# A change to a kernel

A Trainium2 kernel in raw Bass. Each change is traced through the code before it is run; then its result is given, and at the end why.

## The inputs

From the reference program:

~~~python
D_MODEL = 1024
BATCH = 1
SEQ = 256
DEPTH = 1
ML_HEADS = 4
ML_HEAD_DIM = 256
ML_W = ML_HEADS * ML_HEAD_DIM
ML_CHUNK = 64
SC_W = D_MODEL
CONV_K = 3
SB_HEADS = 16
SB_HEAD_DIM = 64
SB_W = SB_HEADS * SB_HEAD_DIM
SB_BLOCK = 128
N_BRANCH = 3
D_FF = 4 * D_MODEL
EPS = 1e-6
SPLIT_SIZES = (ML_W, ML_W, ML_W, ML_W, ML_HEADS, ML_HEADS,
               SC_W, SC_W, SC_W,
               SB_W, SB_W, SB_W,
               D_MODEL, D_MODEL, D_MODEL)
N_IN = sum(SPLIT_SIZES)
LRU_WIDTH = D_MODEL // 4
LRU_BLOCKS = 4
LRU_BLOCK_W = LRU_WIDTH // LRU_BLOCKS
LRU_CONV = 4
LRU_C = 8.0
GLA_HEADS = 4
GLA_DV = (D_MODEL // 4) // GLA_HEADS
GLA_DK = GLA_DV // 2
GLA_GATE_RANK = 16
GLA_TAU = 16.0
GLA_CHUNK = 64
MOBA_HEADS = 8
MOBA_DH = (D_MODEL // 2) // MOBA_HEADS
MOBA_BLOCK = 256
MOBA_TOPK = 3
MOBA_Q_CHUNK = 128
REL_BUCKETS = 32
REL_MAX_DIST = 128
D_FF_2 = -(-8 * D_MODEL // (3 * 256)) * 256
GLA_QK_W = GLA_HEADS * GLA_DK
GLA_V_W = GLA_HEADS * GLA_DV
RMS_EPS = 1e-6
def setup_inputs(seed=0):
    out = dict(first_inputs(seed))
    for name, value in second_inputs(seed + 1).items():
        if name != "x":
            out[name + "_2"] = value
    return out
def setup_inputs(seed=0):
    import zlib
    import numpy as np
    out = dict(_drawn_inputs(seed))
    spreads = {}
    factors = {'ml_norm_g': 4.042,
     'post_mix_norm_2': 3.472,
     'pre_ffn_norm_2': 3.398,
     'post_ffn_norm_2': 17.692,
     'lru_conv_b_2': 2.773,
     'lru_ba_2': 64.0,
     'lru_bx_2': 58.444,
     'gla_gate_b_2': 8.0,
     'gla_norm_2': 5.184,
     'rel_bias_2': 2.998}
    for name, (base, spread) in spreads.items():
        noise = np.random.default_rng([zlib.crc32(name.encode()), seed]).standard_normal(out[name].shape)
        drawn = base * np.exp(spread * noise) if base else spread * noise
        out[name] = __import__('jax').numpy.asarray(drawn.astype(out[name].dtype))
    for name, factor in factors.items():
        out[name] = (out[name] * factor).astype(out[name].dtype)
    return out
~~~

## The kernel

This version passes the check below. Parts that the changes do not touch are left out, as marked.

~~~python
from contextlib import ExitStack
import concourse.bass as bass
import concourse.mybir as mybir
F32 = mybir.dt.float32
F32R = mybir.dt.float32r
ALU = mybir.AluOpType
ACT = mybir.ActivationFunctionType
AX = mybir.AxisListType
P = 128
T = 256
TT = T // P
D = 1024
KD = D // P
NG = 512
UK = 4
EPS = 1e-6
MASKED = -1e30
ML_H, ML_D = 4, 256
SB_H, SB_D = 16, 64
CONV_K = 3
D_FF = 4 * D
KF = D_FF // P
C_MLQ, C_MLK, C_MLV, C_MLO = 0, D, 2 * D, 3 * D
C_IF = 4 * D
C_SCB = C_IF + 2 * ML_H
# ... lines 26 to 31 stand in the diff
D_FF2 = 2816
KF2 = D_FF2 // P
GU = 256
C2_LRU = 0
C2_GQ = 2 * LRU_W
C2_GV = C2_GQ + 2 * GLA_H * GLA_DK
C2_GOUT = C2_GV + GLA_H * GLA_DV + GLA_RANK
C2_MQ = C2_GOUT + GLA_H * GLA_DV
C2_MK, C2_MV = C2_MQ + MB_H * MB_D, C2_MQ + 2 * MB_H * MB_D
BUCKETS = 32
ROOT_FLOOR = 2.0 ** -100
GELU_C = 2.0 * (2.0 / 3.141592653589793) ** 0.5
PIECES = ((0, 2 * P), (2 * P, NG), (NG, D))
LANDS, PARTS = 3, 3
K_ID, K_TRI, K_ONES, K_END = 0, P, 2 * P, 3 * P
# ... lines 47 to 55 left out
def plan_groups():
    g = []
    def halves(name, weight, col, act, form, k=KD):
        for j in range(2):
            g.append((f"{name}{j}", weight, [(col + j * NG, NG)], k, act, form))
    halves("sbq", "w_in", C_SBQ, "xT", "feat")
    halves("sbk", "w_in", C_SBK, "xT", "feat")
    halves("sbv", "w_in", C_SBV, "xT", "tok")
    halves("mlq", "w_in", C_MLQ, "xT", "feat")
    halves("mlk", "w_in", C_MLK, "xT", "feat")
    halves("mlv", "w_in", C_MLV, "xT", "tok")
# ... lines 67 to 70 left out
    for b, col in (("sb", C_GSB), ("ml", C_GML), ("sc", C_GSC)):
        for j in range(2):
            g.append((f"g{b}{j}", "w_in", [(col + j * NG, NG)], KD, "xT", "tok"))
            g.append((f"p{b}{j}", f"w_{b}_proj", [(j * NG, NG)], KD, f"y{b}T", "tok"))
    halves("out", "w_out", 0, "mT", "tok")
    for j in range(D_FF // NG):
        g.append((f"up{j}", "w_up", [(j * NG, NG)], KD, "xT", "feat"))
# ... lines 78 to 84 left out
    g.append(("mv", w2, [(C2_MV, NG)], KD, "xT", "tok"))
    g.append(("mqk1", w2, [(C2_MQ + 2 * P, 2 * P), (C2_MK + 2 * P, 2 * P)], KD, "xT", "feat"))
    halves("mix", "w_out_2", 0, "y2T", "tok")
# ... lines 88 to 95 left out
UNITS[_at:_at + 4] = [(G_AT[f"mix{j}"], k, m) for k, m in ((0, 4), (4, 2), (6, 2)) for j in range(2)]
# ... lines 97 to 103 left out
def readers(name):
    if name[:3] in ("mlo", "gsb", "gml", "gsc", "mix") or name[:2] in ("mv", "dn"):
# ... lines 106 to 127 left out
def build(nc, dram, out):
    ctx = ExitStack()
    def sb(name, shape, dt=F32, stack=None, side="left"):
        return (stack or ctx).enter_context(nc.sbuf_tensor(name, shape, dt, side=side))
    def sem(name):
        return ctx.enter_context(nc.semaphore(name))
    whi = sb("whi", [P, PARTS, UK, NG], F32R)
    wlo = sb("wlo", [P, PARTS, UK, NG], F32R)
    xT_hi = sb("xT_hi", [P, KD, T], F32R)
    xT_lo = sb("xT_lo", [P, KD, T], F32R)
    LC = LRU_W // P
    x_tok = sb("x_tok", [P, TT, D], side="right")
    tok = sb("tok", [P, TT, D], side="right")
    con = sb("con", [P, K_END], side="right")
    diag = sb("diag", [P, TT, P], side="right")
    rows = diag[:, 0, :]
    row = sb("row", [P, T], side="right")
    vecs = sb("vecs", [P, V_ROWS], side="right")
    squares = sb("squares", [P, 7, 2, TT], side="right")
    mean_sq = sb("mean_sq", [P, 7, TT], side="right")
# ... lines 148 to 153 stand in the diff
    negones = con[:, K_ONES:K_ONES + P]
    mix, area = ExitStack(), ExitStack()
    mlqT = sb("mlqT", [P, KD, T], stack=area)
    mlkT = sb("mlkT", [P, KD, T], stack=area)
    area.close()
    ymlT_hi = sb("ymlT_hi", [P, KD, T], F32R, stack=mix)
    ymlT_lo = sb("ymlT_lo", [P, KD, T], F32R, stack=mix)
    ysbT_hi = sb("ysbT_hi", [P, KD, T], F32R, stack=mix)
    ysbT_lo = sb("ysbT_lo", [P, KD, T], F32R, stack=mix)
    sel = sb("sel", [ML_H, ML_H * P], stack=area)
    i_row = sb("i_row", [ML_H, T], stack=area)
    f_row = sb("f_row", [ML_H, T], stack=area)
    e_row = sb("e_row", [ML_H, T], stack=area)
    one_row = sb("one_row", [ML_H, T], stack=area)
    negm_row = sb("negm_row", [ML_H, T], stack=area)
    bm_row = sb("bm_row", [ML_H, T], stack=area)
    early = ExitStack()
    hot = sb("hot", [BUCKETS + 1, 2 * T], stack=early)
    tab = sb("tab", [MB_H, 2 * T], stack=early)
    rel33 = sb("rel33", [BUCKETS + 1, MB_H], stack=early)
    w_if = sb("w_if", [P, KD, 2 * ML_H], stack=early)
    w_if_hi = sb("w_if_hi", [P, KD, 2, 8, ML_H], F32R, stack=early)
    w_if_lo = sb("w_if_lo", [P, KD, 2, 8, ML_H], F32R, stack=early)
    early.close()
    sbw_hi = sb("sbw_hi", [P, 2, 3 * P], F32R, stack=area)
    sbw_lo = sb("sbw_lo", [P, 2, 3 * P], F32R, stack=area)
    sums_r = sb("sums_r", [P, 2 * P], F32R, stack=area)
# ... lines 181 to 190 stand in the diff
    area.close()
    cT = sb("cT", [P, KD, T], stack=mix)
    zT = sb("zT", [P, KD, T + CONV_K - 1], stack=mix)
    conv = sb("conv", [P, 4, T], stack=mix)
    sb("pad0", [P, KD * T - KD * (CONV_K - 1) - 4 * T], stack=mix)
    mlo = sb("mlo", [P, TT, D], stack=mix)
    sbw = sb("sbw", [P, 2, 3 * P], stack=mix)
    sba = sb("sba", [P, 2, 3 * P], stack=mix)
    b_if = sb("b_if", [ML_H, 2], stack=mix)
    c_col = sb("c_col", [P, TT, ML_H], stack=mix)
    floor_col = sb("floor_col", [P, TT, ML_H], stack=mix)
    ml_den = sb("ml_den", [P, 4, TT], stack=mix)
    ml_sq = sb("ml_sq", [P, TT, ML_H], stack=mix)
    ml_ms = sb("ml_ms", [P, TT, ML_H], stack=mix)
    ml_rstd = sb("ml_rstd", [P, TT, ML_H], stack=mix)
    mix.close()
# ... lines 207 to 209 left out
    relu = sb("relu", [P, 2, 2 * NG], stack=ffn)
    relu2 = sb("relu2", [P, 2, 2 * NG], stack=ffn)
    gain_a = sb("gain_a", [P, D], stack=ffn)
    ffn.close()
    two = ExitStack()
    gain_b = sb("gain_b", [P, D], stack=two)
    a2T_hi = sb("a2T_hi", [P, KF2, T], F32R, stack=area)
    a2T_lo = sb("a2T_lo", [P, KF2, T], F32R, stack=area)
    sig2 = sb("sig2", [P, 2, 2 * T], stack=area)
    act2 = sb("act2", [P, 2, 2 * T], stack=area)
    up2 = sb("up2", [P, 2, 2 * T], stack=area)
    mixed = sb("mixed", [P, TT, D], stack=area)
    area.close()
# ... lines 223 to 252 left out
    acc = ctx.enter_context(nc.psum_tensor("acc", [P, 2, 2, NG], F32))
    M = [ctx.enter_context(nc.psum_tensor(f"m{i}", [P, NG], F32)) for i in range(4)]
    landed = [sem(f"landed{i}") for i in range(LANDS)]
    x_in = [sem(f"x_in{t}") for t in range(TT)]
    rows_in, con_in, small_in, gain_in, late_in = (
        sem(n) for n in ("rows_in", "con_in", "small_in", "gain_in", "late_in"))
    tab_out, copies_out, bias_in, stored = (sem(n) for n in ("tab_out", "copies_out", "bias_in", "stored"))
    half_hi, half_lo = sem("half_hi"), sem("half_lo")
    hi_ready, lo_ready, units_done = sem("hi_ready"), sem("lo_ready"), sem("units_done")
    read_act, read_dve = sem("read_act"), sem("read_dve")
    turned, turn_hi, turn_lo = sem("turned"), sem("turn_hi"), sem("turn_lo")
    sq_act, rstd_ready, factor_ready = sem("sq_act"), sem("rstd_ready"), sem("factor_ready")
    diag_ready, row_made, row_ready = sem("diag_ready"), sem("row_made"), sem("row_ready")
    bank_squared = sem("bank_squared")
    xg_ready, gained, x_part = sem("xg_ready"), sem("gained"), sem("x_part")
    norm_act, norm_dve = sem("norm_act"), sem("norm_dve")
# ... lines 269 to 275 stand in the diff
    cols_turned, c_ready, floor_ready = sem("cols_turned"), sem("c_ready"), sem("floor_ready")
    sums_ready, sb_hi, sb_lo = sem("sums_ready"), sem("sb_hi"), sem("sb_lo")
    sb_z, sb_log, sb_t, sb_tm, sb_r, sb_a, sb_am, sb_av, sb_y = (
        sem(n) for n in ("sb_z", "sb_log", "sb_t", "sb_tm", "sb_r", "sb_a", "sb_am", "sb_av", "sb_y"))
    sig_o = sem("sig_o")
    ml_s, ml_w, ml_wm, ml_p, ml_num, ml_y, ml_ss, ml_rs, yml_ready = (
        sem(n) for n in ("ml_s", "ml_w", "ml_wm", "ml_p", "ml_num", "ml_y", "ml_ss", "ml_rs", "yml_ready"))
    ysc_hi, ysc_lo = sem("ysc_hi"), sem("ysc_lo")
    a_hi, a_lo = sem("a_hi"), sem("a_lo")
    mb_s, mb_logit, mb_max_ready, mb_e, mb_pt, mb_p, mb_av, mb_y = (
        sem(n) for n in ("mb_s", "mb_logit", "mb_max_ready", "mb_e", "mb_pt", "mb_p", "mb_av", "mb_y"))
    g_sets, glr_turned, glr_ready, g_gate, g_ln, g_min, g_cum, g_exp, g_qk, g_at, g_atc, g_atm = (
        sem(n) for n in ("g_sets", "glr_turned", "glr_ready", "g_gate", "g_ln", "g_min", "g_cum", "g_exp",
                         "g_qk", "g_at", "g_atc", "g_atm"))
    kl_turned, kl_ready, g_kv, g_state, g_o, g_osq, g_oss, g_rs, g_y, g_sig = (
        sem(n) for n in ("kl_turned", "kl_ready", "g_kv", "g_state", "g_o", "g_osq", "g_oss", "g_rs", "g_y",
                         "g_sig"))
    l_conv, l_gates, l_sig, l_exp, l_m2, l_mult, l_y, l_hi, l_lo, l_gin, l_gel, l_lam, l_sp, l_spn = (
        sem(n) for n in ("l_conv", "l_gates", "l_sig", "l_exp", "l_m2", "l_mult", "l_y", "l_hi", "l_lo",
                         "l_gin", "l_gel", "l_lam", "l_sp", "l_spn"))
    gate2_ready, sig2_ready, act2_ready = sem("gate2_ready"), sem("sig2_ready"), sem("act2_ready")
    act2_hi, act2_lo = sem("act2_hi"), sem("act2_lo")
# ... lines 298 to 304 left out
    def _(sp):
        for t in range(TT):
            sp.dma_start(x_tok[:, t, :], dram["x"][t * P:(t + 1) * P, :]).then_inc(x_in[t], 16)
        sp.dma_start(con[:], dram["con"]).then_inc(con_in, 16)
        sp.dma_start(rows[0:V_ROWS, :], dram["vectors"]).then_inc(rows_in, 16)
        def load(u):
# ... lines 311 to 314 left out
            at = 0
            for i, (col, w) in enumerate(segs):
                src = weights[weight if isinstance(weight, str) else weight[i]]
                sp.dma_start(land[:, u % LANDS, 0:m, at:at + w],
                             src[k * P:(k + m) * P, col:col + w].rearrange("(k p) n -> p k n", p=P)
                             ).then_inc(landed[u % LANDS], 16)
                at += w
        for u in range(NU):
            load(u)
            if u == 1:
                sp.dma_start(w_if[:], dram["w_in"][:, C_IF:C_IF + 2 * ML_H].rearrange(
                    "(k p) n -> p k n", p=P)).then_inc(small_in, 16)
                sp.dma_start(b_if[:], dram["b_if"]).then_inc(small_in, 16)
                sp.dma_start(hot[:], dram["hot"]).then_inc(small_in, 16)
                sp.dma_start(sel[:], dram["sel"]).then_inc(small_in, 16)
                sp.dma_start(rel33[0:BUCKETS, :], dram["rel_bias_2"]).then_inc(small_in, 16)
# ... lines 331 to 336 left out
            if u == FIRST_U["up1"]:
                sp.wait_ge(turn_lo, TURN_AT["merged"] + 4)
                sp.wait_ge(turn_hi, TURN_AT["merged"] + 4)
                sp.dma_start(gain_a[:], dram["norm_final_g"].to_broadcast([P, D])).then_inc(gain_in, 16)
# ... lines 341 to 347 left out
            if u == B2 + 5:
                sp.dma_start(gain_b[:], dram["post_mix_norm_2"].to_broadcast([P, D])).then_inc(gain_in, 16)
# ... lines 350 to 357 left out
            if u == FIRST_U["dn0"]:
                sp.wait_ge(gained, 4)
                sp.dma_start(gain_b[:], dram["post_ffn_norm_2"].to_broadcast([P, D])).then_inc(gain_in, 16)
# ... lines 361 to 367 left out
    def _(pe):
        mm = nc.tensor.matmul
# ... lines 370 to 397 left out
        def product(u, between):
# ... lines 399 to 402 left out
            if k0 == 0 and n >= 2:
                for eng, seen in (("act", read_act), ("dve", read_dve)):
                    if eng in readers(GROUPS[n - 2][0]):
                        pe.wait_ge(seen, reads_before(n - 2, eng))
                if GROUPS[n - 2][0][:3] == "mix":
# ... lines 408 to 410 left out
            for k in range(m):
                if k == (m // 2 if u == 0 else 0):
                    pe.wait_ge(lo_ready, u + 1)
                first, end = k0 + k == 0, k0 + k == kk - 1
# ... lines 415 to 418 left out
                if form == "tok":
                    for t in range(TT):
                        to = acc[:, n % 2, t, 0:w]
                        ts = slice(t * P, (t + 1) * P)
                        mm(to, xh[:, k0 + k, ts], whi[:, s, k, 0:w], start=first, stop=False)
                        mm(to, xh[:, k0 + k, ts], wlo[:, s, k, 0:w], start=False, stop=False)
                        last = mm(to, xl[:, k0 + k, ts], whi[:, s, k, 0:w], start=False, stop=end)
                else:
                    for c in range(w // P):
                        to = acc[:, n % 2, c // 2, (c % 2) * T:(c % 2 + 1) * T]
                        cs = slice(c * P, (c + 1) * P)
                        mm(to, whi[:, s, k, cs], xh[:, k0 + k, :], start=first and c % 2 == 0, stop=False,
                           skip_group_check=True)
                        mm(to, whi[:, s, k, cs], xl[:, k0 + k, :], start=False, stop=False,
                           skip_group_check=True)
                        last = mm(to, wlo[:, s, k, cs], xh[:, k0 + k, :], start=False, stop=end,
# ... lines 435 to 449 left out
        def spread(i, stage):
            pe.wait_ge(diag_ready, i + 1)
            pe.wait_ge(turn_lo, TURN_AT[stage] + 4)
            for t in range(TT):
                last = mm(M[0][:, t * P:(t + 1) * P], negones, diag[:, t, :], start=True, stop=True)
            last.then_inc(row_made, 1)
        def sb_scores(h):
            if h == 0:
                pe.wait_ge(read_dve, reads_before(G_AT["sbv1"], "dve"))
# ... lines 459 to 467 left out
            mm(z[:, 0:T], sbkT[o:o + SB_D, c, 0:P], sbqT[o:o + SB_D, c, :], start=True, stop=True)
            mm(z[:, T:T + P], sbkT[o:o + SB_D, c, P:T], sbqT[o:o + SB_D, c, P:T], start=False, stop=True,
               skip_group_check=True).then_inc(sb_z, 1)
        def sb_remain(h):
# ... lines 472 to 475 left out
            for w in (sbw_hi[:, h % 2], sbw_lo[:, h % 2]):
                mm(z[:, 0:3 * P], sums_r[:, 0:P], w, start=False, stop=True, skip_group_check=True)
                last = mm(z[:, P:T], sums_r[:, P:], w[:, T:3 * P], start=False, stop=True, skip_group_check=True)
            last.then_inc(sb_r, 1)
        def sb_values(h):
            pe.wait_ge(sb_am, h + 1)
            o, a = M[h % 4][:, 3 * P:], sba[:, h % 2]
            v = slice(h * SB_D, (h + 1) * SB_D)
            for to, parts in ((o[:, 0:SB_D], ((0, 0),)), (o[:, SB_D:], ((P, 0), (T, 1)))):
                for at, t in parts:
                    last = mm(to, a[:, at:at + P], sbv[:, t, v], start=False, stop=True, skip_group_check=True)
            last.then_inc(sb_av, 1)
        def if_gates():
            pe.wait_ge(if_lo, 1)
            to = M[3][0:2 * 8 * ML_H, 0:T]
            for k in range(KD):
                hi, lo = (w[:, k].rearrange("p i r h -> p (i r h)") for w in (w_if_hi, w_if_lo))
                mm(to, hi, xT_hi[:, k, :], start=k == 0, stop=False)
                mm(to, hi, xT_lo[:, k, :], start=False, stop=False)
                last = mm(to, lo, xT_hi[:, k, :], start=False, stop=k == KD - 1)
            last.then_inc(if_done, 1)
        def if_cols():
            pe.wait_ge(scans_ready, 1)
            for i, row in enumerate((i_row, bm_row)):
                for t in range(TT):
                    at = (i * TT + t) * ML_H
                    last = nc.tensor.transpose(M[2][:, at:at + ML_H], row[:, t * P:(t + 1) * P],
                                               ident[0:ML_H, 0:ML_H])
            last.then_inc(cols_turned, 1)
        def ml_scores(h):
            s, b = M[2 * (h % 2)], M[2 * (h % 2) + 1]
            if h < 2:
                pe.wait_ge(sb_a, SB_H)
                pe.wait_ge(sb_y, SB_H)
                pe.wait_ge(read_dve, reads_before(G_AT["mlv1"], "dve"))
            else:
                pe.wait_ge(ml_y, h - 1)
            for i in range(2):
                c = 2 * h + i
# ... lines 515 to 532 stand in the diff
                pe.wait_ge(mb_max_ready, h - 1)
            half, c, o = h // 4, h % 4 // 2, MB_D * (h % 2)
            q, k = mbqk[o:o + MB_D, half, c, :], mbqk[o:o + MB_D, half, 2 + c, :]
            s = M[h % 2]
            mm(s[:, 0:P], q[:, 0:P], k[:, 0:P], start=True, stop=True)
            mm(s[:, P:3 * P], q[:, P:T], k, start=True, stop=True).then_inc(mb_s, 1)
        def mb_turn(h):
            pe.wait_ge(mb_e, h + 1)
            if h >= 1:
                pe.wait_ge(mb_p, h)
            for i in range(3):
                last = nc.tensor.transpose(M[2][:, i * P:(i + 1) * P], mbs[:, h % 3, i * P:(i + 1) * P],
                                           ident)
            last.then_inc(mb_pt, 1)
        def mb_values(h):
# ... lines 548 to 554 left out
            v = slice(h * MB_D, (h + 1) * MB_D)
            mm(o[:, 0:MB_D], p[:, 0:P], mbv[:, 0, v], start=True, stop=True)
            mm(o[:, MB_D:2 * MB_D], p[:, P:T], mbv[:, 0, v], start=True, stop=False)
            mm(o[:, MB_D:2 * MB_D], p[:, T:3 * P], mbv[:, 1, v], start=False, stop=True).then_inc(mb_av, 1)
        def gla_rank():
            pe.wait_ge(read_dve, reads_before(G_AT["gv"], "dve"))
# ... lines 561 to 564 left out
        def gla_gate():
            pe.wait_ge(late_in, LATE)
            pe.wait_ge(glr_ready, 1)
            mm(M[1][:, 0:T], gw2[:, :], glrT[:, :], start=True, stop=True).then_inc(g_gate, 1)
        def gla_scores():
            pe.wait_ge(g_qk, 3)
            for t in range(TT):
                ts = slice(t * P, (t + 1) * P)
                for h in range(GLA_H):
                    hs = slice(h * GLA_DK, (h + 1) * GLA_DK)
                    last = mm(M[h][:, ts], kd[hs, ts], qd[hs, ts], start=True, stop=True)
# ... lines 576 to 581 left out
        def gla_additions():
            pe.wait_ge(kl_ready, 1)
            for n in range(3):
                o, t = GLA_CHUNK * (n % 2), n // 2
                last = mm(M[n][:, 0:GD], kl_tok[o:o + GLA_CHUNK, t, :], gv[o:o + GLA_CHUNK, t, 0:GD],
                          start=True, stop=True)
            last.then_inc(g_kv, 1)
        def gla_values():
            pe.wait_ge(g_state, 1)
            pe.wait_ge(g_atm, 1)
            for t in range(TT):
                to = M[3][:, t * GD:(t + 1) * GD]
                for i in range(2):
                    n = 2 * t + i
                    o = GLA_CHUNK * i
                    mm(to[o:o + GLA_CHUNK, :], qd[:, n * GLA_CHUNK:(n + 1) * GLA_CHUNK], gstate[:, n, :],
                       start=True, stop=False, skip_group_check=True)
                for h in range(GLA_H):
                    hs = slice(h * GLA_DV, (h + 1) * GLA_DV)
                    last = mm(to[:, hs], gattn[:, h, t, :], gv[:, t, hs], start=False, stop=True,
                              skip_group_check=True)
            last.then_inc(g_o, 1)
        def lru_gates():
# ... lines 605 to 607 left out
            for i in range(2):
                for c in range(LC):
                    for b in range(2):
                        bs = slice(64 * b, 64 * b + 64)
                        last = mm(M[2 * i + b][bs, c * T:(c + 1) * T], wab[bs, i, c, :], lw[bs, 0, c, :],
# ... lines 613 to 628 left out
        def between(u, k):
            if (u, k) == (LAST_U["psc1"], 2):
                pe.wait_ge(read_dve, reads_before(G_AT["psc0"], "dve"))
                turn("merged", tok, half=0)
            if (u, k) == (FIRST_U["out0"], 2):
                pe.wait_ge(read_dve, reads_before(G_AT["psc1"], "dve"))
                turn("merged", tok, half=1)
            if (u, k) == (LAST_U["out1"], 2):
                pe.wait_ge(read_dve, reads_before(G_AT["out0"], "dve"))
                turn("h2", x_tok, half=0)
            if (u, k) == (FIRST_U["up0"], 2):
                pe.wait_ge(read_dve, reads_before(G_AT["out1"], "dve"))
# ... lines 641 to 677 left out
        for u in range(NU):
# ... lines 679 to 683 left out
            if u == 0:
                pe.wait_ge(small_in, 80)
                pe.wait_ge(pool_set, 1)
                pe.wait_ge(turn_lo, KD // 2)
                mm(M[1][0:MB_H, :], rel33[:, :], hot[:, :], start=True, stop=True).then_inc(tab_done, 1)
# ... lines 689 to 723 left out
    def _(act):
# ... lines 725 to 727 left out
        def link(ins):
            steps[0] += 1
            ins.then_inc(act_step, 1)
            act.wait_ge(act_step, steps[0])
# ... lines 732 to 740 left out
        def square(j, src, junk, halves):
            for t in range(TT):
                cols = slice(halves[0] * NG, (halves[-1] + 1) * NG)
                ins = activate(junk, src[:, t, cols], ACT.Square, scale=D ** -0.5,
# ... lines 745 to 782 left out
        def sb_weights(h):
# ... lines 784 to 786 left out
            activate(sba[:, h % 2], M[h % 4][:, 0:3 * P], ACT.Exp).then_inc(sb_a, 1)
        def ml_weights(h):
            act.wait_ge(ml_s, h + 1)
            act.wait_ge(c_ready, 1)
            b, w = M[2 * (h % 2) + 1], sba[:, h % 2]
            activate(w[:, 0:T], b[:, 0:T], ACT.Exp, bias=c_col[:, 0, h:h + 1])
            activate(w[:, T:3 * P], b[:, P:T], ACT.Exp, bias=c_col[:, 1, h:h + 1]).then_inc(ml_w, 1)
        def ml_squares(h):
            act.wait_ge(ml_y, h + 1)
            for t in range(TT):
                last = activate(sbw[:, t, 0:T], mlo[:, t, h * ML_D:(h + 1) * ML_D], ACT.Square,
# ... lines 798 to 836 left out
        def lru_sigmoids():
            act.wait_ge(l_gates, 1)
            for i, (at, name) in enumerate(((1, "lru_ba_2"), (2, "lru_bx_2"))):
                for c in range(LC):
                    for b in range(2):
                        bs = slice(64 * b, 64 * b + 64)
                        last = activate(lw[bs, at, c, :], M[2 * i + b][bs, c * T:(c + 1) * T], ACT.Sigmoid,
# ... lines 844 to 861 left out
        def moba_weights(at):
            if at in MB_AT and 2 <= MB_AT.index(at) < MB_H + 2:
                mb_weights(MB_AT.index(at) - 2)
        def moba_exps(at):
            if at in MB_AT and MB_AT.index(at) < MB_H:
                mb_exps(MB_AT.index(at))
        for t in range(TT):
            act.wait_ge(x_in[t], 16)
            square_sum = activate(tok[:, 0, :], x_tok[:, t, :], ACT.Square, scale=D ** -0.5,
# ... lines 871 to 884 left out
        for u in range(NU):
# ... lines 886 to 892 left out
            if u == FIRST_U["up0"]:
                turn_split("h2", xT_hi, half=1)
                square(1, x_tok, tok[:, 0, 0:NG], (1,))
            if u == B2:
                turn_split("h3", xT_hi, half=1)
                square(2, x_tok, relu[:, 0, 0:NG], (1,))
                square(3, tok, relu[:, 0, 0:NG], (1,))
            if u == FIRST_U["gu0"]:
# ... lines 901 to 903 left out
                square(5, x_tok, tok[:, 0, 0:NG], (0,))
                turn_split("h4", xT_hi, half=1)
                square(5, x_tok, tok[:, 0, 0:NG], (1,))
# ... lines 907 to 910 left out
            if u == 0:
                act.wait_ge(small_in, 80)
# ... lines 913 to 919 left out
            if u == LAST_U["out1"]:
                act.wait_ge(read_dve, reads_before(G_AT["out0"], "dve"))
                square(1, x_tok, tok[:, 0, 0:NG], (0,))
                turn_split("h2", xT_hi, half=0)
            if u == LAST_U["down0"] + 1:
                act.wait_ge(xg_ready, 1)
                square(2, x_tok, relu[:, 0, 0:NG], (0,))
                square(3, tok, relu[:, 0, 0:NG], (0,))
# ... lines 928 to 940 left out
            if i == 0:
                act.wait_ge(tab_out, 16)
                activate(sums_r[:, :], con[:, K_TRI:K_TRI + 2 * P], ACT.Copy).then_inc(sums_ready, 1)
# ... lines 944 to 946 left out
            if u - 1 in (LAST_U["mlo0"], LAST_U["mlo1"]):
                j = int(u - 1 > LAST_U["mlo0"])
                product_done(f"mlo{j}")
                activate(mlo[:, :, j * NG:(j + 1) * NG], acc[:, G_AT[f"mlo{j}"] % 2], ACT.Exp,
# ... lines 951 to 961 left out
            if ends and name[:3] in ("gsb", "gml", "gsc"):
                product_done(name)
                if name != "gsb0":
                    act.wait_ge(read_dve, reads_before(n - 1, "dve"))
                activate(gate[:], acc[:, n % 2], ACT.Sigmoid).then_inc(read_act, 1)
# ... lines 967 to 970 left out
            if ends and name[:3] == "scb":
                j = int(name[3])
                act.wait_ge(read_dve, reads_before(n, "dve"))
                activate(yscT_hi[:, 4 * j:4 * j + 4, :], conv[:], ACT.Copy).then_inc(ysc_hi, 1)
            if ends and name[:2] == "up":
                j = int(name[2:])
                act.wait_ge(read_dve, reads_before(n, "dve"))
# ... lines 978 to 996 left out
            if u == B2 + 10:
                act.wait_ge(read_dve, reads_before(G_AT["gout"], "dve"))
# ... lines 999 to 1009 left out
            if ends and name == "mv":
                product_done(name)
                for t in range(TT):
                    last = activate(mbv[:, t, :], acc[:, n % 2, t, :], ACT.Copy, scale=factor3[:, t:t + 1])
                last.then_inc(read_act, 1)
            if ends and name[:3] == "mix" or ends and name[:2] == "dn":
                half = int(name[-1])
                first = 0 if name[:3] == "mix" else 4
                product_done(name)
                for t in reversed(range(TT)):
                    if t == 0:
                        act.wait_ge(gained, first + 2 * half + 1)
                    ins = activate(tok[:, t, 0:NG], acc[:, n % 2, t, :], ACT.Square, scale=D ** -0.5,
                                   accum_out=squares[:, 4 if first == 0 else 6, half, t:t + 1])
# ... lines 1024 to 1035 left out
    def _(dve):
        v = nc.vector
        steps = [0]
        def link(ins):
            steps[0] += 1
            ins.then_inc(dve_step, 1)
            dve.wait_ge(dve_step, steps[0])
        def split(u):
# ... lines 1044 to 1049 left out
            v.tensor_tensor(wlo[:, u % PARTS, 0:m, 0:w], land[:, u % LANDS, 0:m, 0:w],
                            whi[:, u % PARTS, 0:m, 0:w].bitcast(F32), ALU.subtract).then_inc(lo_ready, 1)
# ... lines 1052 to 1068 left out
        def turn_split(stage, hi, lo, k_to=0, bank=0, half=None):
            _, kk, gain = [s for s in TURNS if s[0] == stage][0]
            for b in range(kk // 2) if half is None else (2 * half, 2 * half + 1):
                dve.wait_ge(turn_hi, TURN_AT[stage] + b + 1)
                ks = slice(k_to + 2 * b, k_to + 2 * b + 2)
                if gain is None:
                    last = v.tensor_tensor(lo[:, ks, :], M[bank + b][:, :].rearrange("p (k t) -> p k t", k=2),
                                           hi[:, ks, :].bitcast(F32), ALU.subtract)
                else:
                    for i in range(2):
                        g, k = V_AT[gain] + 2 * b + i, k_to + 2 * b + i
                        last = v.scalar_tensor_tensor(out=lo[:, k, :], in0=M[bank + b][:, i * T:(i + 1) * T],
                                                      scalar=vecs[:, g:g + 1], in1=hi[:, k, :].bitcast(F32),
                                                      op0=ALU.mult, op1=ALU.subtract)
# ... lines 1083 to 1090 left out
        def sb_rest(h):
            dve.wait_ge(sb_hi, h + 1)
            v.tensor_tensor(sbw_lo[:, h % 2], sbw[:, h % 2], sbw_hi[:, h % 2].bitcast(F32),
                            ALU.subtract).then_inc(sb_lo, 1)
        def sb_result(h):
            dve.wait_ge(sb_av, h + 1)
            v.tensor_copy(tok[:, :, h * SB_D:(h + 1) * SB_D],
                          M[h % 4][:, 3 * P:].rearrange("p (t d) -> p t d", t=TT)).then_inc(sb_y, 1)
        def ml_products(h):
            dve.wait_ge(ml_wm, h + 1)
            w = sba[:, h % 2]
            v.tensor_tensor(w, M[2 * (h % 2)][:, 0:3 * P], w, ALU.mult).then_inc(ml_p, 1)
        def ml_result(h):
# ... lines 1104 to 1118 stand in the diff
            dve.wait_ge(read_act, reads_before(G_AT[f"mlo{j}"], "act"))
            o = mlo[:, t, j * NG:(j + 1) * NG]
            link(v.tensor_scalar(o, o, 1.0, None, ALU.add))
            link(v.reciprocal(o, o))
        def conv_taps(j):
            for tap in reversed(range(CONV_K)):
                for i in range(4):
                    k = 4 * j + i
                    w = vecs[:, V_AT["conv_w"] + tap * KD + k:V_AT["conv_w"] + tap * KD + k + 1]
                    z = zT[:, k, tap:tap + T]
                    if tap == CONV_K - 1:
                        last = v.tensor_scalar(conv[:, i, :], z, w, None, ALU.mult)
                    else:
# ... lines 1132 to 1155 left out
        def gla_cumulative():
# ... lines 1157 to 1159 left out
            link(v.tensor_tensor(gla[:, 1], gla[:, 1], gla[:, 0], ALU.subtract))
# ... lines 1161 to 1165 left out
            v.tensor_tensor(gla[:, 2].rearrange("p (n c) -> p n c", c=GLA_CHUNK), last, cum,
                            ALU.subtract).then_inc(g_cum, 1)
        def gla_scaled():
            dve.wait_ge(g_exp, 4)
            dve.wait_ge(read_dve, reads_before(G_AT["gqk"], "dve"))
# ... lines 1171 to 1177 left out
        def gla_states():
            dve.wait_ge(g_kv, 1)
            for n in range(3):
                for h in range(GLA_H):
                    ps = slice(h * GLA_DK, (h + 1) * GLA_DK)
                    vs = slice(h * GLA_DV, (h + 1) * GLA_DV)
# ... lines 1184 to 1217 left out
        def lru_conv():
            dve.wait_ge(g_sets, 1)
            dve.wait_ge(read_dve, reads_before(G_AT["lru"], "dve"))
# ... lines 1221 to 1255 left out
        def lru_rest():
            dve.wait_ge(l_hi, 1)
            v.tensor_tensor(y2T_lo[:, 0:LC, :], lw[:, 7], y2T_hi[:, 0:LC, :].bitcast(F32),
                            ALU.subtract).then_inc(l_lo, 1)
        def moba_steps(of):
            for at in of:
                if at in MB_AT:
                    i = MB_AT.index(at)
# ... lines 1264 to 1267 left out
        def relu_rest(name):
            j = int(name[2:])
            dve.wait_ge(a_hi, j + 1)
            v.tensor_tensor(aT_lo[:, 4 * j:4 * j + 4, :].rearrange("p a b -> p (a b)"), relu2[:, j % 2, :],
                            aT_hi[:, 4 * j:4 * j + 4, :].rearrange("p a b -> p (a b)").bitcast(F32),
                            ALU.subtract).then_inc(a_lo, 1)
        def act2_rest(name):
            j = int(name[2:])
            dve.wait_ge(act2_hi, j + 1)
            v.tensor_tensor(a2T_lo[:, 2 * j:2 * j + 2, :].rearrange("p a b -> p (a b)"), act2[:, j % 2, :],
                            a2T_hi[:, 2 * j:2 * j + 2, :].rearrange("p a b -> p (a b)").bitcast(F32),
                            ALU.subtract).then_inc(act2_lo, 1)
# ... lines 1280 to 1293 left out
        v.tensor_tensor(wlo[:, 0, 0:UK // 2, :], land[:, 0, 0:UK // 2, :], whi[:, 0, 0:UK // 2, :].bitcast(F32),
                        ALU.subtract).then_inc(half_lo, 1)
# ... lines 1296 to 1298 left out
        v.tensor_tensor(wlo[:, 0, UK // 2:, :], land[:, 0, UK // 2:, :], whi[:, 0, UK // 2:, :].bitcast(F32),
                        ALU.subtract).then_inc(lo_ready, 1)
        turn_split("x", xT_hi, xT_lo, half=1)
        split(1)
        for u in range(NU):
# ... lines 1304 to 1306 left out
            flat = acc[:, n % 2].rearrange("p a b -> p (a b)")
# ... lines 1308 to 1334 left out
            if u == 0:
                dve.wait_ge(if_hi, 1)
                v.tensor_tensor(w_if_lo[:].rearrange("p k i r h -> p (k i) r h"),
# ... lines 1338 to 1340 left out
                                ALU.subtract).then_inc(if_lo, 1)
# ... lines 1342 to 1353 left out
            if u - 1 in [LAST_U[f"up{i}"] for i in range(D_FF // NG)]:
# ... lines 1355 to 1363 left out
            if u == U_IF + 4:
                dve.wait_ge(e_ready, 1)
                link(v.scalar_tensor_tensor(out=f_row[:, :], in0=f_row[:, :], scalar=0.0, in1=e_row[:, :],
                                            op0=ALU.min, op1=ALU.subtract))
                link(v.tensor_tensor_scan(bm_row[:, :], one_row[:, :], f_row[:, :], 0.0, ALU.mult, ALU.add))
                link(v.tensor_tensor(i_row[:, :], i_row[:, :], bm_row[:, :], ALU.subtract))
                link(v.tensor_tensor_scan(negm_row[:, :], i_row[:, :], i_row[:, :], 0.0, ALU.max, ALU.max))
                link(v.tensor_tensor(bm_row[:, :], bm_row[:, :], negm_row[:, :], ALU.add))
                v.tensor_scalar(negm_row[:, :], negm_row[:, :], -1.0, None, ALU.mult).then_inc(scans_ready, 1)
# ... lines 1373 to 1381 left out
                sb_softplus(i)
            i = u - ML0
            if 0 <= i < ML_H:
                ml_products(i)
            if 1 <= i <= ML_H:
                ml_result(i - 1)
            if ends and name[:3] in ("sbq", "sbk", "mlq", "mlk"):
                j = int(name[3])
                to = {"sbq": sbqT, "sbk": sbkT, "mlq": mlqT, "mlk": mlkT}[name[:3]]
                by = {"sbq": SB_D ** -0.5, "mlk": ML_D ** -0.5}.get(name[:3], 1.0)
                product_done(name)
                v.tensor_scalar(to[:, 4 * j:4 * j + 4, :].rearrange("p a b -> p (a b)"), flat, by, None,
                                ALU.mult).then_inc(read_dve, 1)
# ... lines 1395 to 1402 stand in the diff
                j = int(name[3])
                product_done(name)
                v.tensor_copy(cT[:, 4 * j:4 * j + 4, :].rearrange("p a b -> p (a b)"), flat).then_inc(read_dve, 1)
            if ends and name[:3] == "scu":
                j = int(name[3])
                product_done(name)
                if j == 0:
                    link(v.memset(zT[:, :, 0:CONV_K - 1], 0.0))
                v.tensor_tensor(zT[:, 4 * j:4 * j + 4, CONV_K - 1:], flat.rearrange("p (a b) -> p a b", b=T),
                                cT[:, 4 * j:4 * j + 4, :], ALU.mult).then_inc(read_dve, 1)
                dve.wait_ge(read_dve, reads_before(n, "dve"))
                if j == 0:
                    conv_taps(0)
            if ends and name[:3] == "scb":
                j = int(name[3])
                product_done(name)
                v.tensor_tensor(conv[:].rearrange("p a b -> p (a b)"), flat,
                                conv[:].rearrange("p a b -> p (a b)"), ALU.mult).then_inc(read_dve, 1)
                dve.wait_ge(read_dve, reads_before(n, "dve"))
                dve.wait_ge(ysc_hi, j + 1)
                v.tensor_tensor(yscT_lo[:, 4 * j:4 * j + 4, :], conv[:], yscT_hi[:, 4 * j:4 * j + 4, :].bitcast(F32),
                                ALU.subtract).then_inc(ysc_lo, 1)
# ... lines 1425 to 1427 left out
            if u == TURN_SB:
                turn_split("ysb", ysbT_hi, ysbT_lo)
                dve.wait_ge(ml_rs, 1)
                y = mlo[:].rearrange("p t (h d) -> p (t h) d", d=ML_D)
                v.tensor_tensor(y, y, ml_rstd[:].rearrange("p t h -> p (t h)").unsqueeze(2).to_broadcast(
                    [P, TT * ML_H, ML_D]), ALU.mult).then_inc(yml_ready, 1)
            if u == TURN_ML:
                turn_split("yml", ymlT_hi, ymlT_lo)
            if ends and name[:3] in ("psb", "pml", "psc"):
# ... lines 1437 to 1439 left out
                m = tok[:, :, j * NG:(j + 1) * NG]
                if name[:3] == "psb":
                    v.tensor_tensor(m, acc[:, n % 2], gate[:], ALU.mult).then_inc(read_dve, 1)
                else:
                    link(v.tensor_tensor(gated[:], acc[:, n % 2], gate[:], ALU.mult))
                    v.tensor_tensor(m, m, gated[:], ALU.add).then_inc(read_dve, 1)
            if ends and name[:3] == "out" or ends and name[:4] == "down":
                j = int(name[-1])
                product_done(name)
                x = x_tok[:, :, j * NG:(j + 1) * NG]
                v.tensor_tensor(x, acc[:, n % 2], x, ALU.add).then_inc(read_dve, 1)
            if ends and name[:4] == "down":
                dve.wait_ge(read_dve, reads_before(n, "dve"))
                dve.wait_ge(gain_in, 16)
                cols = slice(j * NG, (j + 1) * NG)
                v.tensor_tensor(tok[:, :, cols], x_tok[:, :, cols],
                                gain_a[:, cols].unsqueeze(1).to_broadcast([P, TT, NG]), ALU.mult).then_inc(xg_ready, 1)
            if ends and name[:2] == "up":
# ... lines 1458 to 1462 left out
                v.scalar_tensor_tensor(out=relu[:, j % 2, :].rearrange("p (a b) -> p a b", b=T),
                                       in0=flat.rearrange("p (a b) -> p a b", b=T), scalar=0.0,
                                       in1=along(4), op0=ALU.max, op1=ALU.mult).then_inc(read_dve, 1)
# ... lines 1466 to 1489 left out
            if ends and name in ("mqk0", "mqk1", "gqk", "gv", "gout", "lru"):
# ... lines 1491 to 1493 left out
                if name[:3] == "mqk":
                    qk = mbqk[:, int(name[3])]
                    v.scalar_tensor_tensor(out=qk[:, 0:2], in0=acc[:, n % 2, 0, :].rearrange("p (a b) -> p a b", b=T),
                                           scalar=MB_D ** -0.5, in1=along(2), op0=ALU.mult, op1=ALU.mult)
                    last = v.tensor_tensor(qk[:, 2:4], acc[:, n % 2, 1, :].rearrange("p (a b) -> p a b", b=T),
                                           along(2), ALU.mult)
                elif name == "gqk":
                    last = v.tensor_tensor(gqk[:], acc[:, n % 2, 0, :].rearrange("p (a b) -> p a b", b=T), along(2),
# ... lines 1502 to 1505 left out
                else:
                    to = {"gv": gv, "gout": gout}[name]
                    for t in range(TT):
                        last = v.tensor_scalar(to[:, t, :], acc[:, n % 2, t, 0:width(n)], factor3[:, t:t + 1], None,
                                               ALU.mult)
                last.then_inc(read_dve, 1)
            if ends and name[:3] == "mix" or ends and name[:2] == "dn":
                j = int(name[-1])
                product_done(name)
                dve.wait_ge(gain_in, 32 if name[:3] == "mix" else 48)
                cols = slice(j * NG, (j + 1) * NG)
                for t in range(TT):
                    if t == 1:
                        dve.wait_ge(bank_squared, j + (1 if name[:3] == "mix" else 3))
                    v.tensor_tensor(mixed[:, t, cols], acc[:, n % 2, t, :], gain_b[:, cols],
# ... lines 1521 to 1525 left out
            if ends and name[:2] == "gu":
# ... lines 1527 to 1533 left out
                v.tensor_tensor(a.rearrange("p (a b) -> p a b", b=T), acc[:, n % 2, 0, :].rearrange(
                    "p (a b) -> p a b", b=T), along(2), ALU.mult).then_inc(gate2_ready, 1)
                v.tensor_tensor(up2[:, j % 2, :].rearrange("p (a b) -> p a b", b=T), acc[:, n % 2, 1, :].rearrange(
                    "p (a b) -> p a b", b=T), along(2), ALU.mult).then_inc(read_dve, 1)
                dve.wait_ge(sig2_ready, j + 1)
                dve.wait_ge(read_dve, reads_before(n, "dve"))
# ... lines 1540 to 1542 left out
    def _(pool):
        g = nc.gpsimd
        steps = [0]
        def link(ins):
            steps[0] += 1
            ins.then_inc(pool_step, 1)
            pool.wait_ge(pool_step, steps[0])
        signalled = {}
        def signal(ins, to):
            signalled[to] = signalled.get(to, 0) + 1
            ins.then_inc(to, 1)
            pool.wait_ge(to, signalled[to])
        def inverse_root(j, squares_done):
            for half, (seen, count) in enumerate(squares_done):
                pool.wait_ge(seen, count)
                if half == 0:
                    link(g.tensor_scalar(mean_sq[:, j, :], squares[:, j, 0, :], EPS, None, ALU.add))
                else:
                    link(g.tensor_tensor(mean_sq[:, j, :], mean_sq[:, j, :], squares[:, j, half, :], ALU.add))
            signal(g.tensor_tensor(rstd[:, j, :], mean_sq[:, j, :], mhalf[:].to_broadcast([P, TT]),
                                   ALU.pow), rstd_ready)
        def keep(view, above):
            w = view.rearrange("p (a c) -> p a c", c=P)[:, 0:3:2, :]
            return g.affine_select(out=w, in_=w, pattern=[[0, 2], [1, P]], compare_op=above, fill=0.0, base=0,
                                   channel_multiplier=-1)
# ... lines 1568 to 1573 stand in the diff
                    pool.wait_ge(sb_a, h + 1)
                    signal(keep(sba[:, h % 2], ALU.is_gt), sb_am)
            if i < SB_H:
                for h in (i, i + 1):
                    pool.wait_ge(sb_t, h + 1)
                    signal(keep(sbw[:, h % 2], ALU.is_gt), sb_tm)
        for h in range(ML_H):
            pool.wait_ge(ml_w, h + 1)
            signal(keep(sba[:, h % 2], ALU.is_ge), ml_wm)
        pool.wait_ge(ml_ss, ML_H)
        link(g.tensor_scalar(ml_ms[:], ml_sq[:], 1.0 / ML_D, EPS, ALU.mult, ALU.add))
        signal(g.tensor_tensor(ml_rstd[:].rearrange("p t h -> p (t h)"), ml_ms[:].rearrange("p t h -> p (t h)"),
                               mhalf[:].to_broadcast([P, TT * ML_H]), ALU.pow), ml_rs)
# ... lines 1587 to 1594 left out
        signal(g.tensor_tensor(rstd[:, 3, :], ms, mhalf[:].to_broadcast([P, TT]), ALU.pow), rstd_ready)
        signal(g.tensor_tensor(factor3[:, :], rstd[:, 2, :], rstd[:, 3, :], ALU.mult), factor_ready)
# ... lines 1597 to 1599 left out
        signal(g.memset(gstate[:], 0.0), g_sets)
        pool.wait_ge(g_atc, 1)
        link(g.affine_select(out=gattn[:], in_=gattn[:], pattern=[[0, GLA_H], [0, TT], [1, P]],
                             compare_op=ALU.is_ge, fill=0.0, base=0, channel_multiplier=-1))
        signal(g.memset(gattn[0:GLA_CHUNK, :, :, GLA_CHUNK:P], 0.0), g_atm)
        pool.wait_ge(g_oss, 1)
        link(g.tensor_scalar(gss[:, 1, :], gss[:, 0, :], 1.0 / GLA_DV, EPS, ALU.mult, ALU.add))
        signal(g.tensor_tensor(gss[:, 2, :], gss[:, 1, :], mhalf[:].to_broadcast([P, TT * GLA_H]),
# ... lines 1608 to 1617 left out
def constants():
    import numpy as np
    con = np.zeros((P, K_END), np.float32)
    con[:, K_ID:K_ID + P] = np.eye(P)
    con[:, K_TRI:K_TRI + P] = -np.tril(np.ones((P, P)))
    con[:, K_ONES:K_ONES + P] = -1.0
    sel = np.repeat(np.eye(ML_H), P, axis=1).astype(np.float32)
# ... lines 1625 to 1634 left out
    return {"con": con, "sel": sel, "hot": hot}
def kernel(**inputs):
# ... lines 1637 to 1656 left out
    out = nc.dram_tensor("out", (T, D), F32, kind="ExternalOutput").ap()
    build(nc, dram, out)
    r = run_bass_kernel_spmd(nc, [{"in_" + name: a for name, a in arrays.items()}], core_ids=[0])
    return r.results[0]["out"].reshape(1, T, D)
~~~

## The check

Each version is built for the chip and then run in the instruction-level simulator with its race detector on. The run must end, and the outputs must be finite and agree with the reference within bounds. A version can fail by a data race, a semaphore race, a deadlock, NaN or inf, wrong values, a read of memory that it has not written, or a refusal by the build. The simulator fills memory that was never written with NaN and refuses most reads of bytes that still belong to an earlier tile.

## Change 1, to the kernel above

~~~diff
--- before.py
+++ after.py
@@ -26,6 +26,7 @@
 C_SCC, C_SCU = C_SCB + D, C_SCB + 2 * D
 C_SBQ, C_SBK, C_SBV = C_SCB + 3 * D, C_SCB + 4 * D, C_SCB + 5 * D
 C_GML, C_GSC, C_GSB = C_SCB + 6 * D, C_SCB + 7 * D, C_SCB + 8 * D
+SPLIT_AT = 32
 LRU_W, LRU_TAPS, LRU_C = 256, 4, 8.0
 GLA_H, GLA_DK, GLA_DV, GLA_RANK, GLA_CHUNK, GLA_TAU = 4, 32, 64, 16, 64, 16.0
 MB_H, MB_D = 8, 64
@@ -148,6 +149,8 @@
     rstd = sb("rstd", [P, 7, TT], side="right")
     factor3 = sb("factor3", [P, TT], side="right")
     mhalf = sb("mhalf", [P, 1], side="right")
+    sel_r = sb("sel_r", [SPLIT_AT + ML_H, ML_H * P], F32R, side="right")
+    m_parts = sb("m_parts", [SPLIT_AT + ML_H, T], F32R, side="right")
     land = sb("land", [P, LANDS, UK, NG], side="right")
     lamb = sb("lamb", [P, 8, LC], side="right")
     ident = con[:, K_ID:K_ID + P]
@@ -181,10 +184,11 @@
     area.close()
     yscT_hi = sb("yscT_hi", [P, KD, T], F32R, stack=mix)
     yscT_lo = sb("yscT_lo", [P, KD, T], F32R, stack=mix)
-    mlv = sb("mlv", [P, TT, D], stack=area)
+    mlv = sb("mlv", [P, TT, ML_H, ML_D + 1], stack=area)
     area.close()
     gate = sb("gate", [P, TT, NG], stack=mix)
     gated = sb("gated", [P, TT, NG], stack=mix)
+    sb("pad1", [P, TT * ML_H], stack=mix)
     sbqT = sb("sbqT", [P, KD, T], stack=area)
     sbkT = sb("sbkT", [P, KD, T], stack=area)
     sbv = sb("sbv", [P, TT, D], stack=area)
@@ -269,7 +273,7 @@
     act_step, dve_step, pool_step = sem("act_step"), sem("dve_step"), sem("pool_step")
     vecs_turned, vecs_ready, tab_done, tab_ready = (
         sem(n) for n in ("vecs_turned", "vecs_ready", "tab_done", "tab_ready"))
-    pool_set = sem("pool_set")
+    pool_set, m_split = sem("pool_set"), sem("m_split")
     if_hi, if_lo, if_done = sem("if_hi"), sem("if_lo"), sem("if_done")
     rows_ready, e_ready, scans_ready = (
         sem(n) for n in ("rows_ready", "e_ready", "scans_ready"))
@@ -515,18 +519,15 @@
                 mm(s[:, 0:T], mlkT[:, c, 0:P], mlqT[:, c, :], start=i == 0, stop=i == 1, skip_group_check=True)
                 mm(s[:, T:T + P], mlkT[:, c, P:T], mlqT[:, c, P:T], start=False, stop=i == 1,
                    skip_group_check=True)
-            mm(b[:, 0:T], sel[:, h * P:(h + 1) * P], negm_row[:, :], start=True, stop=True).then_inc(ml_s, 1)
+            if h == 0:
+                pe.wait_ge(m_split, 1)
+            mm(b[:, 0:T], sel_r[:, h * P:(h + 1) * P], m_parts[:, :], start=True, stop=True).then_inc(ml_s, 1)
         def ml_values(h):
             pe.wait_ge(ml_p, h + 1)
-            o, b, w = M[2 * (h % 2)], M[2 * (h % 2) + 1], sba[:, h % 2]
-            v = slice(h * ML_D, (h + 1) * ML_D)
-            ones = con[:, K_ONES:K_ONES + 1]
-            mm(o[:, 0:ML_D], w[:, 0:P], mlv[:, 0, v], start=True, stop=True)
-            mm(o[:, ML_D:], w[:, P:T], mlv[:, 0, v], start=True, stop=False)
-            mm(o[:, ML_D:], w[:, T:T + P], mlv[:, 1, v], start=False, stop=True)
-            mm(b[:, T:T + 1], w[:, 0:P], ones, start=True, stop=True)
-            mm(b[:, T + 1:T + 2], w[:, P:T], ones, start=True, stop=False)
-            mm(b[:, T + 1:T + 2], w[:, T:T + P], ones, start=False, stop=True).then_inc(ml_num, 1)
+            w, first, second = sba[:, h % 2], M[2 * (h % 2)][:, 0:ML_D + 1], M[2 * (h % 2) + 1][:, 0:ML_D + 1]
+            mm(first, w[:, 0:P], mlv[:, 0, h, :], start=True, stop=True)
+            mm(second, w[:, P:T], mlv[:, 0, h, :], start=True, stop=False)
+            mm(second, w[:, T:T + P], mlv[:, 1, h, :], start=False, stop=True).then_inc(ml_num, 1)
         def mb_scores(h):
             pe.wait_ge(read_dve, reads_before(G_AT[f"mqk{h // 4}"], "dve"))
             if h >= 2:
@@ -1104,15 +1105,17 @@
             dve.wait_ge(ml_num, h + 1)
             if h == 0:
                 dve.wait_ge(floor_ready, 1)
-            o, b = M[2 * (h % 2)], M[2 * (h % 2) + 1]
-            link(v.tensor_copy(ml_den[:, 0], b[:, T:T + TT]))
+            o = [M[2 * (h % 2) + t] for t in range(TT)]
+            for t in range(TT):
+                last = v.tensor_copy(ml_den[:, 0, t:t + 1], o[t][:, ML_D:ML_D + 1])
+            link(last)
             link(v.scalar_tensor_tensor(out=ml_den[:, 1], in0=ml_den[:, 0], scalar=-1.0, in1=ml_den[:, 0],
                                         op0=ALU.mult, op1=ALU.max))
             link(v.tensor_tensor(ml_den[:, 2], ml_den[:, 1], floor_col[:, :, h], ALU.max))
             link(v.reciprocal(ml_den[:, 3], ml_den[:, 2]))
             for t in range(TT):
                 y = mlo[:, t, h * ML_D:(h + 1) * ML_D]
-                last = v.scalar_tensor_tensor(out=y, in0=o[:, t * ML_D:(t + 1) * ML_D],
+                last = v.scalar_tensor_tensor(out=y, in0=o[t][:, 0:ML_D],
                                               scalar=ml_den[:, 3, t:t + 1], in1=y, op0=ALU.mult, op1=ALU.mult)
             last.then_inc(ml_y, 1)
         def output_gate(j, t):
@@ -1395,8 +1398,13 @@
             if ends and name[:3] in ("sbv", "mlv"):
                 j = int(name[3])
                 product_done(name)
-                v.tensor_copy((sbv if name[0] == "s" else mlv)[:, :, j * NG:(j + 1) * NG],
-                              acc[:, n % 2]).then_inc(read_dve, 1)
+                if name[0] == "s":
+                    last = v.tensor_copy(sbv[:, :, j * NG:(j + 1) * NG], acc[:, n % 2])
+                else:
+                    v.memset(mlv[:, :, 2 * j:2 * j + 2, ML_D:ML_D + 1], 1.0)
+                    last = v.tensor_copy(mlv[:, :, 2 * j:2 * j + 2, 0:ML_D],
+                                         acc[:, n % 2].rearrange("p t (h d) -> p t h d", d=ML_D))
+                last.then_inc(read_dve, 1)
             if 0 <= u - GATE0 < 2 * TT:
                 output_gate((u - GATE0) // TT, (u - GATE0) % TT)
             if ends and name[:3] == "scc":
@@ -1568,6 +1576,15 @@
         link(g.memset(mhalf[:], -0.5))
         signal(g.memset(rel33[BUCKETS:BUCKETS + 1, :], 1.0), pool_set)
         inverse_root(0, [(sq_act, 1)])
+        link(g.memset(sel_r[:].bitcast(F32), 0.0))
+        link(g.memset(m_parts[:].bitcast(F32), 0.0))
+        pool.wait_ge(small_in, 80)
+        for at in (0, SPLIT_AT):
+            link(g.tensor_copy(sel_r[at:at + ML_H, :], sel[:, :]))
+        pool.wait_ge(scans_ready, 1)
+        link(g.tensor_copy(m_parts[0:ML_H, :], negm_row[:, :]))
+        signal(g.tensor_tensor(m_parts[SPLIT_AT:SPLIT_AT + ML_H, :], negm_row[:, :],
+                               m_parts[0:ML_H, :].bitcast(F32), ALU.subtract), m_split)
         for i in range(0, SB_H + 2, 2):
             if i >= 2:
                 for h in (i - 2, i - 1):
~~~

### Trace

1. The diff in order.
- `SPLIT_AT = 32` is new.
- Right side: `sel_r` [36, 512] and `m_parts` [36, 256], both F32R.
- `mlv` becomes [P, 2, 4, 257], and `pad1` adds 8 words after `gated`.
- `m_split` is a new semaphore.
- `ml_scores` multiplies `sel_r` by `m_parts` after `m_split >= 1` at h = 0.
- `ml_values` writes columns 0:257 of M[2(h%2)] and M[2(h%2)+1], and the six products become three.
- `ml_result` reads column 256 of each bank and the values from both banks.
- The DVE evacuation of `mlv` gains a memset of the last column and a four-dimensional copy.
- Pool gains two memsets, three copies and a subtraction, placed before the SB loop.

2. Left stack, relative to the base of mix. `mlqT` and `mlkT` take 0 to 16384, then close, and the four yml/ysb tensors take 0 to 32768. The two `yscT` tensors end at 49152. `mlv` is 2*4*257*4 = 8224 bytes and ends at 57376. Over it lie `gate` 4096 + `gated` 4096 + `pad1` 32 = 8224, also ending at 57376. `sbqT`, `sbkT` and `sbv` start there, so the wider `mlv` touches none of them. `cT` 8192 + `zT` 8256 + `conv` 4096 + `pad0` 4032 = 24576 still matches the three SB tensors, so `mlo` begins exactly at their end.

3. Does the 32-byte shift expose a later tensor? The FFN set may now meet the tail of `cT` where it met only its neighbour before. `cT` is last read by DVE in `scu`, followed by `dve.wait_ge(read_dve, reads_before(n, "dve"))`, and the first relu writes are on DVE much later. The first FFN lines are left out, as are the second layer's tensors after `mixed`. Nothing printed puts a live tensor on the shifted edge.

4. Space, in bytes. The fixed left part is whi 24576 + wlo 24576 + xT 16384 = 65536. Mix is 57376 + 24576 + mlo 8192 + sbw 3072 + sba 3072 + about 200 = about 96490. The right side was x_tok and tok 16384, con 1536, diag and row 2048, vecs at most 512 if `V_ROWS` is at most 128, land 24576 and small ones about 300, so about 45360. It gains 2048 + 1024. The sum is about 210460, against about 208 KiB with the default DMA scratch. It fits for this phase. The total of the second layer cannot be formed.

5. Who writes `sel_r` before PE reads it? `g.memset(sel_r[:].bitcast(F32), 0.0)` covers partitions 0 to 35. Then `pool.wait_ge(small_in, 80)` holds until all five DMAs (w_if, b_if, hot, sel, rel33; 5*16 = 80) are in. The copies go to partitions 0:4 and 32:36. Rows 4 to 31 are zeros, not NaN. `m_parts` is treated alike: the high part goes to 0:4, the rest to 32:36. The sum over 36 rows is hi[h] + lo[h], the old `negm_row[h]` to two rounded parts. The selector's ones are exact.

6. Pool order. Consecutive Pool instructions are no barrier between the Q7 cores, as the Trainium skill's GPSIMD engine reference states. The chain is linked: each memset and copy goes through `link`, which waits on `pool_step`. The subtraction reads `m_parts[0:ML_H]` after its link and signals `m_split`. Its two inputs both start at partition 0 and its output at 32. Whether a Q7 core may write another core's partitions in such a copy is not said outright; the reference describes cores working on their own 16, and this remains a risk. PSUM is not touched.

7. Is the memset through `bitcast(F32)` acceptable to an F32R matmul? Zero needs no rounding, and every non-zero value is written by an instruction with an F32R output. The Trainium skill does not say that a builder traces the rounding of each writer. That is the open point for a refusal.

8. Can `pool.wait_ge(scans_ready, 1)` ahead of the SB loop block? DVE gives `scans_ready` at `U_IF + 4`, from `e_ready`. If DVE reached SB work first, it could await `sb_tm` products that Pool has not made. `U_IF` and the SB start are left out. But `if_cols` writes M[2] after only `scans_ready`, with no wait on any SB read, while `sb_scores` uses all four banks. `sums_r` also lies over `w_if_hi` and `w_if_lo`, read by `if_gates`. The scans therefore belong ahead of SB in the passing program. `inverse_root(0)` still signals before the new waits, so the first rstd is not delayed.

9. Reuse of `sel` and `negm_row`, which lie under `yscT_hi`. Their reader is now Pool. Its links complete before Pool's later `ml_wm`, which leads to `ml_p`, `ml_num`, `ml_y` and ACT's `ml_squares`, ahead of the `scb` write. The reuse is ordered through that chain.

10. PSUM at h = 0: scores in M[0], broadcast in M[1]. ACT reads M[1] and gives `ml_w`; Pool gives `ml_wm`; DVE reads M[0] and gives `ml_p`. Only then does PE write M[0][:, 0:257] and M[1][:, 0:257]. Each bank holds one group: M[0] has start and stop, M[1] start then accumulate. Width 257 is within 512. h = 1 uses M[2] and M[3]. h = 2 waits for `ml_y >= 1`, after both banks are read. h = 3 waits for 2. No second group opens in a bank, so no clear of bits hurts a partial sum.

11. `ml_result`: column 256 of bank t holds the sum for token tile t. The sum was negated by the -1 column of `con` and no longer is. `max(-x, x)` gives the same magnitude, so the sign change is neutral. Both copies precede `link(last)` on one strict FIFO engine, and the link waits for the second. The scalar `ml_den[:, 3, t]` is read after its own link.

12. `mlv` filling: for j = 0 heads 0 and 1, for j = 1 heads 2 and 3. The source [P,2,512] is viewed as [P,2,2,256], equal to the destination. The memset fills [P,2,2,1]. One `read_dve` increment per group remains, so `reads_before` keeps its count, and `ml_scores` waits for `mlv1`. The memset sits in front of the incrementing copy on DVE. `gate` overwrites `mlv` only after ACT has met `ml_y`, as `ml_squares` shows.

13. Operand pairing: `sel_r` and `m_parts` are both F32R, K = 36 from partition 0, M = 128, N = 256. `w` and `mlv` are both F32. Neither pair mixes types.

14. Weighing. No certain fault was found. The riskiest new access is PE's read of `m_parts`, closed by `pe.wait_ge(m_split, 1)` behind the linked Pool chain. What remains is a refusal over the bitcast memsets, or over space in unseen lines. The forecast is a pass.

Verdict before the run: it passes the check (chance of passing: 70 in 100).

### Result

The version passed the check. It also gave the right result on a Trainium2 chip.

## Why change 1 passed

A near version failed with a data race:

~~~text
RaceCondition: Single-core race (core 0)
WRITE(w_if_hi) without proper synchronization with prior op WRITE(mlv) which is Pool instruction #10, but this WRITE is only synchronized with Pool instructions through #9.
Prior Instruction I-9330 :  PL Memset wait:S[rstd_ready]>=1 out=[dt.float32@mlv_set+256:[[2056, 128], [257, 8]]] mode=Const constant=1065353216  update:S[pool_set]++1
Current Instruction I-6949 : ACT Activation wait:S[small_in]>=80 out=[dt.float32r@w_if_hi_set:[[512, 128], [1, 512]]] in=[dt.float32@w_if_set:[[64, 128], [4, 16], [0, 8], [1, 4]], 0, 1, 0] func=ActivationFunctionType.Copy  update:S[if_hi]++1
~~~

From that version to this one:

~~~diff
--- before.py
+++ after.py
@@ -150,4 +150,6 @@
     factor3 = sb("factor3", [P, TT], side="right")
     mhalf = sb("mhalf", [P, 1], side="right")
+    sel_r = sb("sel_r", [SPLIT_AT + ML_H, ML_H * P], F32R, side="right")
+    m_parts = sb("m_parts", [SPLIT_AT + ML_H, T], F32R, side="right")
     land = sb("land", [P, LANDS, UK, NG], side="right")
     lamb = sb("lamb", [P, 8, LC], side="right")
@@ -169,6 +171,4 @@
     negm_row = sb("negm_row", [ML_H, T], stack=area)
     bm_row = sb("bm_row", [ML_H, T], stack=area)
-    sel_r = sb("sel_r", [SPLIT_AT + ML_H, ML_H * P], F32R, stack=area)
-    m_parts = sb("m_parts", [SPLIT_AT + ML_H, T], F32R, stack=area)
     early = ExitStack()
     hot = sb("hot", [BUCKETS + 1, 2 * T], stack=early)
@@ -189,4 +189,5 @@
     gate = sb("gate", [P, TT, NG], stack=mix)
     gated = sb("gated", [P, TT, NG], stack=mix)
+    sb("pad1", [P, TT * ML_H], stack=mix)
     sbqT = sb("sbqT", [P, KD, T], stack=area)
     sbkT = sb("sbkT", [P, KD, T], stack=area)
@@ -524,6 +525,4 @@
         def ml_values(h):
             pe.wait_ge(ml_p, h + 1)
-            if h == 0:
-                pe.wait_ge(pool_set, 2)
             w, first, second = sba[:, h % 2], M[2 * (h % 2)][:, 0:ML_D + 1], M[2 * (h % 2) + 1][:, 0:ML_D + 1]
             mm(first, w[:, 0:P], mlv[:, 0, h, :], start=True, stop=True)
@@ -1403,4 +1402,5 @@
                     last = v.tensor_copy(sbv[:, :, j * NG:(j + 1) * NG], acc[:, n % 2])
                 else:
+                    v.memset(mlv[:, :, 2 * j:2 * j + 2, ML_D:ML_D + 1], 1.0)
                     last = v.tensor_copy(mlv[:, :, 2 * j:2 * j + 2, 0:ML_D],
                                          acc[:, n % 2].rearrange("p t (h d) -> p t h d", d=ML_D))
@@ -1577,5 +1577,4 @@
         signal(g.memset(rel33[BUCKETS:BUCKETS + 1, :], 1.0), pool_set)
         inverse_root(0, [(sq_act, 1)])
-        signal(g.memset(mlv[:, :, :, ML_D:ML_D + 1], 1.0), pool_set)
         link(g.memset(sel_r[:].bitcast(F32), 0.0))
         link(g.memset(m_parts[:].bitcast(F32), 0.0))
~~~

The weak place is the ones column of `mlv`, because `mlv` shares bytes with the early tensors. In the near version Pool wrote it at the start, with `signal(g.memset(mlv[:, :, :, ML_D:ML_D + 1], 1.0), pool_set)`. `sel_r` and `m_parts` also stood in `area` there, which pushed the early tensors up by 3072 bytes. Counted from the base of `mix`, `w_if_hi` then held 48416 to 50464, and the first ones column sits at 49152 + 1024 = 50176. ACT's write of `w_if_hi` was synchronized with Pool only through #9, and the memset is #10. That is the pair in the message. If ACT writes last, it also spoils the first ones column.

Here `v.memset(mlv[:, :, 2 * j:2 * j + 2, ML_D:ML_D + 1], 1.0)` runs on DVE after `product_done(name)`, just before the copy that increments `read_dve`. `ml_scores` waits for `reads_before(G_AT["mlv1"], "dve")`, so the near version's `pool_set` wait is not needed. With the two tensors on the right side, `w_if_hi` ends at 47392 and `w_if_lo` at 49440. Only `w_if_lo` reaches into `mlv`, below the ones column. The rule comes from the message: overlapping writes by two engines need a semaphore path between them.

The trace in hindsight. The forecast was right. Step 12 decided it: the memset follows the product and stands before the incrementing copy. Step 2 is incomplete: it compares `mlv` with `gate`, `gated`, `pad1` and the SB tensors, but not with the early ones, where `w_if_lo` overlaps its first 288 bytes. The near version failed in that kind of overlap. Steps 3 and 8, the order of `gate` after `ml_y` in step 12, and the second-layer total in step 4 rest on left-out lines or inference. The result settles the doubts on space, the bitcast memsets and the wait on `scans_ready` for the build and simulator. The right result on the chip supports the Pool copies to partition 32, since the cores count from the operand's start partition.

To carry over. When a constant column is added to a tensor that shares bytes with earlier tensors, add up the byte ranges of all of them and check that its fill comes after their last use. A fill on the same engine as the data's own compute write, behind that write's wait and ahead of its increment, takes that write's ordering.
